# A change to a kernel

A Trainium2 kernel in raw Bass. Each change is traced through the code before it is run; then its result is given, and at the end why.

## The inputs

From the reference program:

~~~python
D_MODEL = 1024
BATCH = 1
SEQ = 512
DEPTH = 1
CTX_LEN = 256
GRID_W = 64
RET_W = D_MODEL // 2
RET_HEADS = 4
RET_HEAD_DIM = RET_W // RET_HEADS
FOURIER_W = D_MODEL - RET_W
FOURIER_GROUPS = 4
FOURIER_GROUP_DIM = FOURIER_W // FOURIER_GROUPS
MIX_W = RET_W + FOURIER_W
IN_W = 4 * RET_W + FOURIER_W
D_FF = ((8 * D_MODEL // 3 + 127) // 128) * 128
CONV_WIDTH = 3
CHUNK = 128
ROPE_BASE = 10000.0
NORM_EPS = 1e-6
N_MOD = 6
CONV_WIDTH_2 = D_MODEL // 2
CONV_KERNEL = 31
N_HEADS = 8
HEAD_DIM = 64
ATT_WIDTH = N_HEADS * HEAD_DIM
N_BRANCH = 2
D_FF_2 = -(-8 * D_MODEL // (3 * 256)) * 256
IN_COLS = 2 * CONV_WIDTH_2 + 3 * ATT_WIDTH + N_BRANCH * D_MODEL
Q_BLOCK = 128
EPS = 1e-6
_drawn_inputs = setup_inputs
def setup_inputs(seed=0):
    out = dict(first_inputs(seed))
    for name, value in second_inputs(seed + 1).items():
        if name != "x":
            out[name + "_2"] = value
    return out
def setup_inputs(seed=0):
    import zlib
    import numpy as np
    out = dict(_drawn_inputs(seed))
    spreads = {}
    factors = {'conv_b': 5.012,
     'pre_mix_g_2': 5.974,
     'post_mix_g_2': 6.766,
     'pre_ffn_g_2': 16.84,
     'post_ffn_g_2': 29.122,
     'conv_b_2': 8.0,
     'conv_ln_g_2': 29.369,
     'conv_ln_b_2': 28.141}
    for name, (base, spread) in spreads.items():
        noise = np.random.default_rng([zlib.crc32(name.encode()), seed]).standard_normal(out[name].shape)
        drawn = base * np.exp(spread * noise) if base else spread * noise
        out[name] = __import__('jax').numpy.asarray(drawn.astype(out[name].dtype))
    for name, factor in factors.items():
        out[name] = (out[name] * factor).astype(out[name].dtype)
    return out
~~~

## The kernel

This version passes the check below. Parts that the changes do not touch are left out, as marked.

~~~python
from contextlib import ExitStack
import numpy as np
import concourse.bass as bass
from concourse import mybir
P = 128
D, L, LC = 1024, 512, 256
KT = D // P
TT, TC = L // P, LC // P
HEADS, HD = 4, 128
RET = HEADS * HD
GROUPS = 4
FF = ((8 * D // 3 + 127) // 128) * 128
FT = FF // P
ROW = 64
NH2, HD2 = 8, 64
CW = 512
CT = CW // P
TAPS = 31
EPS = 1e-6
CH = 2048
NEG = -1e30
C_KV, C_Q, C_F, C_DFT, C_G = 0, 4, 6, 8, 10
C_OUT = 12
C_UP = 16
C_DOWN = C_UP + FT
C_U = C_DOWN + 12
# ... lines 27 to 29 left out
C_UP2 = C_O + 4
# ... lines 31 to 39 stand in the diff
VAT = {}
_at = 0
for _n, _w in VECS:
    VAT[_n] = _at
    _at += _w
NV = _at
B_OUT, B_UP = 0, KT
# ... lines 47 to 52 left out
SHIFT_AT, SCALE_AT, GATE_AT = {1: 8, 2: 32, 3: 56}, {1: 16, 2: 40, 3: 64}, {0: 0, 1: 24, 2: 48, 3: 72}
Z_BANKS = (0, 1, 2, 3, 6, 7)
# ... lines 55 to 61 stand in the diff
    stack = ExitStack()
    with stack:
        KB = 1024
        base = [(nc.sbuf_base + 31) // 32 * 32]
        def fix(name, shape, dt=F):
            size = int(np.prod(shape[1:])) * 4
            t = nc.alloc_sbuf_tensor_at(name, shape, dt, offset=base[0])
            base[0] += (size + 31) // 32 * 32
            return t
        def over(name, shape, at, dt=F):
            return nc.alloc_sbuf_tensor_at(name, shape, dt, offset=int(at))
        vec = fix("vec", [P, NV])
# ... lines 74 to 90 stand in the diff
        H0 = base[0]
# ... lines 92 to 98 stand in the diff
        vF = over("vF", [P, TT, RET], U + 16 * KB)
# ... lines 100 to 103 left out
        sH, sL = over("sH", [P, 2, HEADS, P], U + 48 * KB, R), over("sL", [P, 2, HEADS, P], U + 52 * KB, R)
# ... lines 105 to 111 stand in the diff
        csqacc = over("csqacc", [P, LC], U + 96 * KB)
# ... lines 113 to 116 left out
        csdH, csdL = over("csdH", [P, 256], U + 93.5 * KB, R), over("csdL", [P, 256], U + 94.5 * KB, R)
# ... lines 118 to 127 left out
        mixH, mixL = over("mixH", [P, KT, L], U + 32 * KB, R), over("mixL", [P, KT, L], U + 48 * KB, R)
        GH, GL = over("GH", [P, FT, L], U, R), over("GL", [P, FT, L], U + 44 * KB, R)
        tmp1 = over("tmp1", [P, 4, L], U)
        tA, tB = over("tA", [P, 2, L], U + 88 * KB), over("tB", [P, 2, L], U + 92 * KB)
# ... lines 132 to 135 left out
        v2F = over("v2F", [P, TT, CW], U + 48 * KB)
# ... lines 137 to 151 stand in the diff
            def __getattr__(self, name):
                if name not in sems:
                    sems[name] = stack.enter_context(nc.semaphore(name))
# ... lines 155 to 158 left out
        ada_in = [stack.enter_context(nc.semaphore(f"ada_half{i}_in")) for i in range(2)]
        def v(name, i, n=1):
            return vec[:, VAT[name] + i:VAT[name] + i + n]
        def step(n, of):
            return 1 if n < of - 1 else 17 - of
        def done(c, n, of):
            return 16 * c + (n + 1 if n < of - 1 else 16)
# ... lines 166 to 179 left out
            def link(self, ins):
                self.n += 1
                ins.then_inc(self.sem, 1)
                self.eng.wait_ge(self.sem, self.n if self.extra is None else self.extra + self.n)
            def enter(self, i, per):
                self.extra, self.start, self.per = i * per, self.n, per
            def leave(self, passes):
                assert self.n - self.start == self.per, self.n - self.start
                self.n, self.extra = self.start + passes * self.per, None
        @block.sync
# ... lines 190 to 196 stand in the diff
                    for j in range(2):
                        half = slice(j * KT // 2, (j + 1) * KT // 2)
                        sp.dma_start(xT[:, half, :], x_t[:, half, :]).then_inc(s.x_in, 16)
            sp.dma_start(csd_in[:, :], csd).then_inc(s.csd_in, 16)
# ... lines 201 to 242 stand in the diff
# ... lines 243 to 265 left out
        def _(act):
            A = nc.scalar.activation
            own = Chain(act, s.act_own)
            def split_hi(c, slot, first=False):
                act.wait_ge(raw_in[slot], c * 8 + 16 - 8 * slot)
                if not first:
                    act.wait_ge(s.mm_done, 16 * c - 16)
                A(WH[:, slot, :], raw[:, slot, :], ACT.Copy).then_inc(s.hi_done, 1)
# ... lines 274 to 314 left out
            for d in range(2):
                for h in range(HEADS):
                    A(zeta[:, d, h, :], v("mpos", d * TC, TC), ACT.Exp,
# ... lines 318 to 330 stand in the diff
# ... lines 331 to 470 left out
            out_norm_square(0, C_OUT)
# ... lines 472 to 490 stand in the diff
                split_hi(C_U + i + 1, (i + 1) % 2)
                act.wait_ge(s.mm_done, done(C_U + i, 1, 2))
# ... lines 493 to 570 left out
        def _(dve):
            V = nc.vector
            TT_, TS, STT = V.tensor_tensor, V.tensor_scalar, V.scalar_tensor_tensor
            own = Chain(dve, s.dve_own)
# ... lines 575 to 603 stand in the diff
# ... lines 604 to 622 left out
            own.link(TT_(lg[:, 0, :], lg[:, 0, :], lg[:, 1, :], sub))
# ... lines 624 to 637 stand in the diff
                STT(gm[:, j, :], mod0[:, 8:16, j], 1.0, v("g0", 0, KT), add, mult).then_inc(s.mod0_ready, 1)
# ... lines 639 to 661 left out
            for p in range(2):
# ... lines 663 to 668 left out
                for tt in range(TC):
# ... lines 670 to 672 left out
                    for d in range(2):
                        for h in range(2):
                            ins = TS(kctmp[:, d, P * h:P * h + P], bank[2 + tt][:, P * h:P * h + P],
                                     zeta[:, d, 2 * p + h, tt:tt + 1], None, mult)
# ... lines 677 to 683 stand in the diff
                    V.tensor_copy(vF[:, 2 * n:2 * n + 2, 256 * p:256 * p + 256],
                                  bank[n][:, :].rearrange("p (t e) -> p t e", t=2)).then_inc(s.v_read, 1)
# ... lines 686 to 692 stand in the diff
                own.link(TS(decay[h % 2][:, :], bandT[:, :], lg[:, 1, HEADS + h:HEADS + h + 1], None, mult))
                STT(decay[h % 2][:, :], bandT[:, :], lg[:, 0, h:h + 1], decay[h % 2][:, :], mult, ALU.min)\
                    .then_inc(s.decay_arg, 1)
            for p in range(2):
                split_lo(C_Q + p + 1, 1 - p)
                for n in range(2):
                    rope_tile(2 * p + n, qtmp, bank[n], qH, qL, 2 * p + n, done(C_Q + p, n, 2), s.q_swap, s.q_sum,
                              s.q_hi, s.q_lo)
                    if p and n == 0:
                        dve.wait_ge(s.band_in, 16)
# ... lines 703 to 709 stand in the diff
# ... lines 710 to 723 left out
            for i in range(TT * HEADS + 1):
# ... lines 725 to 742 left out
# ... lines 743 to 749 stand in the diff
                    i = 2 * p + n
                    dve.wait_ge(s.f_hi, i + 1)
                    TT_(fL[:, i, :], bank[2 + n][:, :], fH[:, i, :], sub).then_inc(s.f_lo, 1)
# ... lines 753 to 759 stand in the diff
# ... lines 760 to 762 left out
                    TT_(fcL[:, g % 2, 2 * n:2 * n + 2, :], bank[n][:, :].rearrange("p (t e) -> p t e", t=2),
                        fcH[:, g % 2, 2 * n:2 * n + 2, :], sub).then_inc(s.fc_lo, 1)
# ... lines 765 to 775 stand in the diff
                    dve.wait_ge(s.mix_hi, g)
                    TT_(mixL[:, 3 + g, :], bank[4 + (g - 1) % 2][:, :], mixH[:, 3 + g, :], sub).then_inc(s.mix_lo, 1)
            for p in range(2):
                split_lo(C_G + p + 1, 1 - p)
                for n in range(2):
                    i = 2 * p + n
                    dve.wait_ge(s.g_silu, i + 1)
# ... lines 783 to 789 stand in the diff
            def out_tile(m, n):
                dve.wait_ge(s.ysq_ready, m * KT + n + 1)
                TS(yT[:, n, :], bank[n % 4][:, :], gp[:, n:n + 1], None, mult).then_inc(s.bank_free, 1)
                if 1 <= n < KT - 1:
                    if n > 1:
                        dve.wait_ge(s.ysq_used, 6 * m + n - 1)
                    TT_(sqacc[:, :], sqacc[:, :], scratch[:, n % 2, :], add).then_inc(s.ysq_used, 1)
            def add_and_norm(m, free0):
# ... lines 798 to 804 stand in the diff
# ... lines 805 to 810 left out
# ... lines 811 to 822 stand in the diff
            def down_phase(m, c0, free0, skip):
                post_gain(m)
                for p in range(4):
# ... lines 826 to 883 stand in the diff
# ... lines 884 to 896 left out
            for c0, ready in ((C_K2, s.k2_hi), (C_V2, s.mm_done), (C_Q2, s.q2_hi)):
                for i in range(4):
# ... lines 899 to 910 left out
                    ins.then_inc(s.bank_free, 1)
# ... lines 912 to 917 stand in the diff
                    own.link(TS(rstd[:, :], bank[6][:, :], 1.0 / CW, None, mult))
# ... lines 919 to 978 left out
        def _(pe):
# ... lines 980 to 984 left out
            def have(c):
                pe.wait_ge(s.lo_done, c + 1)
            def wblock(slot, k, a, b):
                return WH[:, slot, 256 * k + a:256 * k + b], WL[:, slot, 256 * k + a:256 * k + b]
            def project(o, slot, n, src_h, src_l, ks, start=True, stop=True, ready=None):
                for x, (kb, k) in enumerate(ks):
                    if ready is not None:
                        pe.wait_ge(ready[0], ready[1] + x + 1)
                    wh, wl = wblock(slot, kb, P * n, P * n + P)
                    ins = mm3(o, wh, wl, src_h[:, k, :], src_l[:, k, :], start and x == 0, stop and x == len(ks) - 1)
                return ins
            def project_pair(slot, src_h, src_l, ks, ready, of):
                for x, (kb, k) in enumerate(ks):
                    pe.wait_ge(ready[0], ready[1] + x + 1)
                    for n in range(2):
                        wh, wl = wblock(slot, kb, P * n, P * n + P)
                        ins = mm3(bank[n][:, :], wh, wl, src_h[:, k, :], src_l[:, k, :], x == 0, x == len(ks) - 1)
# ... lines 1002 to 1038 stand in the diff
                    mm(bank[6][:, 0:LC], ones[:, :], csqacc[:, :], start=True, stop=True).then_inc(s.cstat_done, 1)
# ... lines 1040 to 1048 stand in the diff
                have(c)
# ... lines 1050 to 1068 left out
                for tt in range(TC):
# ... lines 1070 to 1075 left out
                    for k in range(KT):
                        pe.wait_ge(s.hc_lo, k + 1)
                        wh, wl = wblock(slot, k, 0, 256)
# ... lines 1079 to 1085 stand in the diff
                    if b < 2:
# ... lines 1087 to 1089 left out
                    for half in range(2):
                        hh, hl = (hH, hL) if b < 2 else (hcH, hcL)
                        tt = 2 * b + half if b < 2 else half
                        for k in range(KT):
                            wh, wl = wblock(slot, k, 0, 256)
                            ts = slice(P * tt, P * tt + P)
# ... lines 1096 to 1102 stand in the diff
# ... lines 1103 to 1106 left out
                    project(bank[n][:, :], p, n, hH, hL, ALL).then_inc(s.mm_done, step(n, 2))
# ... lines 1108 to 1114 stand in the diff
                    pe.wait_ge(s.oroot_ready, h)
                mm(bank[1][:, :], ones[:, :], scratch[:, 1, :], start=True, stop=True).then_inc(s.ostat_done, 1)
# ... lines 1117 to 1145 left out
            for p in range(2):
                have(C_F + p)
                for n in range(2):
# ... lines 1149 to 1151 left out
                        pe.wait_ge(s.cross_read, HEADS)
# ... lines 1153 to 1159 stand in the diff
            for g in range(GROUPS + 1):
# ... lines 1161 to 1190 left out
            for p in range(2):
                have(C_G + p)
                for n in range(2):
                    if p:
                        pe.wait_ge(s.g_silu, n + 1)
# ... lines 1196 to 1202 stand in the diff
                pe.wait_ge(s.ysq_ready, (m + 1) * KT)
                mm(bank[4][:, :], ones[:, :], scratch[:, 1, :], start=False, stop=True).then_inc(s.ystat_done, 1)
            def x_stats(m):
                for k in range(KT):
                    pe.wait_ge(s.xsq_ready, (m - 1) * KT + k + 1)
                    mm(bank[5][:, :], ones[:, :], squares[k % 4], start=(k == 0), stop=(k == KT - 1))\
# ... lines 1209 to 1215 stand in the diff
                        t = 2 * p + n
                        if free0 + t >= 4:
                            free(free0 + t)
                        else:
                            pe.wait_ge(s.g_silu, 4)
                        if p:
# ... lines 1222 to 1232 stand in the diff
                for p in range(4):
                    for j in range(3):
# ... lines 1235 to 1237 left out
                        for n in range(2):
# ... lines 1239 to 1243 left out
                            if j == 2:
# ... lines 1245 to 1270 stand in the diff
                for x in range(2):
                    free(B_U + 2 * i + x)
                    if i:
# ... lines 1274 to 1281 stand in the diff
# ... lines 1282 to 1291 left out
# ... lines 1292 to 1297 stand in the diff
# ... lines 1298 to 1377 left out
def tiles(w, cols):
    k = w.shape[0] // P
    return np.concatenate([w[:, c].reshape(k, P, -1) for c in cols], axis=2).transpose(1, 0, 2)
def col(i, width=P):
    return slice(i * width, (i + 1) * width)
def weight_stream(w_in, w_out, w_up, w_down, w_in2, w_conv, w_att, w_o, w_ffn_in, w_ffn_out, dft):
    out = np.zeros((N_CHUNKS, P, CH), np.float32)
    def put(c, w, cols, at=0):
# ... lines 1386 to 1421 left out
    rope = np.stack([np.concatenate([cos, cos]), np.concatenate([-sin, sin])], 1).astype(f32)
    band = (np.arange(BAND)[None, :] - np.arange(P)[:, None] - (TT - 1) * P).astype(f32)
    pos = np.broadcast_to(np.arange(1, L + 1, dtype=f32), (P, L)).copy()
    e = np.outer(np.arange(P), np.arange(P)) % P * (2 * np.pi / P)
    csd = (np.concatenate([np.cos(e), np.sin(e)], 1) / 256.0).astype(f32)
# ... lines 1427 to 1429 left out
    masks = np.stack([np.eye(P), np.where(key >= query, NEG, 0.0), np.where(key >= query, -1.0, 0.0),
                      -np.ones((P, P))], 1).astype(f32)
    return rope, band, pos, csd, dft, masks
def kernel(x, c, ctx, c_ctx, w_ada, b_ada, g_mix_pre, g_mix_post, g_ffn_pre, g_ffn_post, w_in,
# ... lines 1434 to 1440 left out
    def feature_major(a, n):
        return np.ascontiguousarray(np.asarray(a).reshape(n, KT, P).transpose(2, 1, 0))
    rope, band, pos, csd, dft, masks = tables()
    decays = np.concatenate([np.asarray(ret_decay_fwd)[0], np.asarray(ret_decay_bwd)[0]])
    m = np.arange(LC, dtype=np.float32).reshape(TC, P).T
    vecs = np.concatenate(
        [vt(c), vt(c_ctx), vt(c_2), vt(b_ada), vt(ada_b_2), vt(g_mix_pre), vt(g_mix_post), vt(g_ffn_pre),
         vt(g_ffn_post), vt(pre_mix_g_2), vt(post_mix_g_2), vt(pre_ffn_g_2), vt(post_ffn_g_2), vt(conv_w),
         vt(conv_b), vt(conv_w_2), vt(conv_b_2), vt(conv_ln_g_2), vt(conv_ln_b_2),
# ... lines 1450 to 1459 stand in the diff
    out = nc.dram_tensor("out_t", (P, KT, L), mybir.dt.float32, kind="ExternalOutput").ap()
    build(nc, out=out, **args)
    r = run_bass_kernel_spmd(nc, [arrays], core_ids=[0])
    return r.results[0]["out_t"].transpose(2, 1, 0).reshape(1, L, D)
~~~

## The check

Each version is built for the chip and then run in the instruction-level simulator with its race detector on. The run must end, and the outputs must be finite and agree with the reference within bounds. A version can fail by a data race, a semaphore race, a deadlock, NaN or inf, wrong values, a read of memory that it has not written, or a refusal by the build. The simulator fills memory that was never written with NaN and refuses most reads of bytes that still belong to an earlier tile.

## Change 1, to the kernel above

~~~diff
--- before.py
+++ after.py
@@ -31,9 +31,12 @@
 C_DOWN2 = C_UP2 + FT
 N_CHUNKS = C_DOWN2 + 12
 ADA_FIRST = 8
-ADA_LATER = 40
-JOBS_UP = 14
-JOBS_DOWN = JOBS_UP + FT // 2
+ADA_W = 1024
+ADA_GROUPS = 10
+STEPS_UP = 24
+STEPS_DOWN = STEPS_UP + FT
+STEPS_U = STEPS_DOWN + 24
+STEPS = KT * ADA_GROUPS
 VECS = [("c", KT), ("cc", KT), ("c2", KT), ("b_ada", 48), ("b_ada2", 48), ("g0", KT), ("p0", KT), ("g1", KT),
         ("p1", KT), ("g2", KT), ("p2", KT), ("g3", KT), ("p3", KT), ("cw", 3 * 2 * FT), ("cb", 2 * FT),
         ("cw2", TAPS * CT), ("cb2", CT), ("lng", CT), ("lnb", CT), ("dec", 2 * HEADS), ("mpos", 2 * TC)]
@@ -55,7 +58,7 @@
 SP_AT = (0, P, 3 * P, 6 * P)
 POOL_TILES, DVE_TILES = (2, 5), (0, 1, 3, 4, 6, 7)
 BAND = L + (TT - 1) * P
-def build(nc, weights, ada, x_t, ctx_t, vecs, rope, band, pos, csd, masks, out):
+def build(nc, weights, ada, ada_later, x_t, ctx_t, vecs, rope, band, pos, csd, masks, sel, out):
     F, R = mybir.dt.float32, mybir.dt.float32r
     ALU, ACT = mybir.AluOpType, mybir.ActivationFunctionType
     mult, add, sub = ALU.mult, ALU.add, ALU.subtract
@@ -74,17 +77,17 @@
         ones = fix("ones", [P, P])
         csil = fix("csil", [P, KT, 2])
         csil2 = fix("csil2", [P, KT])
-        csil_up = fix("csil_up", [P, FT // 2, KT])
         rstd = fix("rstd", [P, L])
         scratch = fix("scratch", [P, 2, L])
-        ada_acc = fix("ada_acc", [P, 2, 256])
+        ada_acc = fix("ada_acc", [P, ADA_W])
+        quarter = fix("quarter", [P, ADA_GROUPS * 32])
+        selT = fix("selT", [P, 32])
         mod0 = fix("mod0", [P, 16, 2])
-        mod = fix("mod", [P, 2 * ADA_LATER])
+        mod = fix("mod", [P, KT * ADA_GROUPS])
         gm = fix("gm", [P, 2, KT])
         gp = fix("gp", [P, KT])
         lg = fix("lg", [P, 3, 2 * HEADS])
         eps = fix("eps", [P, 1])
-        ident2 = fix("ident2", [2, 2])
         zeta = fix("zeta", [P, 2, HEADS, TC])
         base[0] = (base[0] + 1023) // 1024 * 1024
         xT = fix("xT", [P, KT, L])
@@ -92,7 +95,7 @@
         hH, hL = fix("hH", [P, KT, L], R), fix("hL", [P, KT, L], R)
         raw = fix("raw", [P, 2, CH])
         WH, WL = fix("WH", [P, 2, CH], R), fix("WL", [P, 2, CH], R)
-        ada_half = fix("ada_half", [P, 2, CH // 2])
+        ada_half = fix("ada_half", [P, 2, ADA_W])
         U = base[0]
         adaf = over("adaf", [P, ADA_FIRST, CH], U)
         kH, kL = over("kH", [P, HEADS, L], U, R), over("kL", [P, HEADS, L], U + 8 * KB, R)
@@ -105,7 +108,6 @@
         hcH, hcL = over("hcH", [P, KT, LC], U + 56 * KB, R), over("hcL", [P, KT, LC], U + 64 * KB, R)
         qtmp = over("qtmp", [P, 4, L], U + 56 * KB)
         kcH, kcL = over("kcH", [P, TC, 2, 256], U + 72 * KB, R), over("kcL", [P, TC, 2, 256], U + 76 * KB, R)
-        m0row = over("m0row", [2, 16 * P], U + 64 * KB)
         csd_in = over("csd_in", [P, 256], U + 72 * KB)
         ctxT = over("ctxT", [P, KT, LC], U + 76 * KB)
         vcH, vcL = over("vcH", [P, TC, 256], U + 80 * KB, R), over("vcL", [P, TC, 256], U + 82 * KB, R)
@@ -137,15 +139,15 @@
         gates = over("gates", [P, 16, L], U + 64 * KB)
         mgH, mgL = over("mgH", [P, KT, L], U + 64 * KB, R), over("mgL", [P, KT, L], U + 80 * KB, R)
         spH = (over("spH0", [P, 1280], H0, R), over("spH1", [P, 1280], U + 96 * KB, R))
-        spL = (over("spL0", [P, 1280], H0 + 5 * KB, R), over("spL1", [P, 1280], U + 101 * KB, R))
+        spL = (over("spL0", [P, 1280], H0 + 5 * KB, R), over("spL1", [P, 1280], U + 58 * KB, R))
         atF = over("atF", [P, 4, L], H0 + 10 * KB)
         maskR = over("maskR", [P, 4, P], U + 56 * KB, R)
         sptmp = over("sptmp", [P, 2, L], H0 + 20 * KB)
         spF = over("spF", [P, 2, L], H0 + 24 * KB)
-        mask_in = over("mask_in", [P, 4, P], U + 58 * KB)
-        lnsq = over("lnsq", [P, CT, L], U + 96 * KB)
+        mask_in = over("mask_in", [P, 4, P], U + 101 * KB)
+        lnsq = over("lnsq", [P, CT, L], U)
         cH, cL = over("cH", [P, CT, L], U, R), over("cL", [P, CT, L], U + 8 * KB, R)
-        assert U + 106 * KB <= nc.sbuf_usable_end, (U, nc.sbuf_usable_end)
+        assert U + 103.5 * KB <= nc.sbuf_usable_end, (U, nc.sbuf_usable_end)
         bank = [stack.enter_context(nc.psum_tensor(f"bank{i}", [P, 512], F)) for i in range(8)]
         sems = {}
         class Sems:
@@ -190,7 +192,6 @@
         def _(sp):
             sp.dma_start(vec[:, :], vecs).then_inc(s.vec_in, 16)
             sp.dma_start(ctxT[:, :, :], ctx_t).then_inc(s.ctx_in, 16)
-            sp.dma_start(ident2[:, :], masks[0:2, 0, 0:2]).then_inc(s.ident2_in, 16)
             for i in range(ADA_FIRST):
                 sp.dma_start(adaf[:, i, :], ada[i]).then_inc(adaf_in[i], 16)
                 if i == 1:
@@ -201,42 +202,47 @@
             for j in range(2):
                 sp.dma_start(raw[:, j, :], weights[j]).then_inc(raw_in[j], 16)
             for j in range(2):
-                sp.dma_start(ada_half[:, j, :], ada[ADA_FIRST, :, j * (CH // 2):(j + 1) * (CH // 2)])\
-                    .then_inc(ada_in[j], 16)
+                sp.dma_start(ada_half[:, j, :], ada_later[j]).then_inc(ada_in[j], 16)
+            sp.dma_start(selT[:, :], sel).then_inc(s.sel_in, 16)
             sp.dma_start(ropeT[:, :, :], rope).then_inc(s.rope_in, 16)
             sp.dma_start(bandT[:, :], band).then_inc(s.band_in, 16)
             sp.dma_start(posT[:, :], pos).then_inc(s.pos_in, 16)
             def load_chunk(c, slot):
                 sp.wait_ge(s.lo_done, c - 1)
                 sp.dma_start(raw[:, slot, :], weights[c]).then_inc(raw_in[slot], 16)
-            def load_half_job(a, j):
-                sp.wait_ge(s.ada_read, 2 * a + (j - 1))
-                sp.dma_start(ada_half[:, j, :], ada[a + ADA_FIRST, :, j * (CH // 2):(j + 1) * (CH // 2)])\
-                    .then_inc(ada_in[j], 16)
-            def load_job(a):
-                for j in range(2):
-                    load_half_job(a, j)
-            job = 1
-            for c in range(2, C_UP + 3):
+            def load_step(a):
+                sp.wait_ge(s.ada_read, a - 1)
+                sp.dma_start(ada_half[:, a % 2, :], ada_later[a]).then_inc(ada_in[a % 2], 16)
+            for c in range(2, C_OUT):
                 load_chunk(c, c % 2)
-                if c == 2 or c - 2 in (C_DFT + 1, C_G):
-                    continue
-                load_job(job)
-                job += 1
-            assert job == JOBS_UP + 1, job
+                if c == C_G + 1:
+                    load_step(16)
+                    load_step(17)
+                elif c not in (2, C_G):
+                    load_step(2 * c - 4)
+                    load_step(2 * c - 3)
+            load_chunk(C_OUT, C_OUT % 2)
+            for c in range(C_OUT + 1, C_OUT + 4):
+                load_chunk(c, c % 2)
+                load_step(2 * (c - C_OUT) + 16)
+                load_step(2 * (c - C_OUT) + 17)
+            for c in range(C_UP, C_UP + 2):
+                load_chunk(c, c % 2)
+                load_step(STEPS_UP + c - C_UP)
+            load_chunk(C_UP + 2, 0)
             load_chunk(C_UP + 3, 1)
-            with sp.Fori(0, FT // 2) as i:
-                for j in range(2):
-                    load_chunk(2 * i + (C_UP + 4 + j), j)
-                    load_half_job(i + JOBS_UP + 1, j)
-            load_job(JOBS_DOWN + 1)
-            with sp.Fori(0, 6) as i:
-                for j in range(2):
-                    load_chunk(2 * i + (C_DOWN + 4 + j), j)
-                    load_job(2 * i + (JOBS_DOWN + 2 + j))
-            load_chunk(C_DOWN + 16, 0)
-            load_job(ADA_LATER - 1)
-            load_chunk(C_DOWN + 17, 1)
+            for t in range(FT):
+                load_chunk(C_UP + 4 + t, t % 2)
+                load_step(STEPS_UP + 2 + t)
+            for q in range(12):
+                load_step(STEPS_DOWN + 2 + 2 * q)
+                load_step(STEPS_DOWN + 3 + 2 * q)
+                load_chunk(C_DOWN + 4 + q, q % 2)
+            for i in range(4):
+                for a in range(STEPS_U + 2 + 3 * i, min(STEPS_U + 5 + 3 * i, STEPS)):
+                    load_step(a)
+                if i < 2:
+                    load_chunk(C_U + 4 + i, i % 2)
             sp.wait_ge(s.mm_done, 16 * C_U)
             sp.dma_start(mask_in[:, :, :], masks).then_inc(s.mask_in, 16)
             with sp.Fori((C_DOWN + 18) // 2, (C_MERGE + 2) // 2) as i:
@@ -318,13 +324,9 @@
                       scale=lg[:, 0, d * HEADS + h:d * HEADS + h + 1]).then_inc(s.zeta_exp, 1)
             act.wait_ge(s.xstat_done, 1)
             inverse_root(rstd[:, :], bank[5][:, :], 1.0 / D, s.xroot_ready)
-            for q in range(4):
-                act.wait_ge(s.mod0_sum, 2 * q + 2)
-                A(m0row[:, 4 * P * q:4 * P * (q + 1)], bank[q][0:2, :], ACT.Copy).then_inc(s.mod0_row, 1)
-                if q == 2:
-                    act.wait_ge(s.csd_in, 16)
-                    A(csdH[:, :], csd_in[:, :], ACT.Copy).then_inc(s.csd_hi, 1)
-                    split_hi(0, 0, True)
+            act.wait_ge(s.csd_in, 16)
+            A(csdH[:, :], csd_in[:, :], ACT.Copy).then_inc(s.csd_hi, 1)
+            split_hi(0, 0, True)
             act.wait_ge(s.mod0_ready, 2)
             norm_hi(0, tmp0, hH, L, s.norm_mul, s.h_hi, lambda k: mod0[:, k, 0:1])
             norm_hi(0, tmp0, hcH, LC, s.cnorm_mul, s.hc_hi, lambda k: mod0[:, k, 1:2])
@@ -472,19 +474,17 @@
             next_norm(1)
             act.preload_act_table(ACT.Silu)
             split_hi(C_UP + 1, 1)
-            with act.Fori(0, FT // 2) as i:
-                for j in range(2):
-                    for x, tmp in enumerate((tA, tB)):
-                        act.wait_ge(s.mm_done, 32 * i + done(C_UP + j, x, 2))
-                        w = VAT["cw"] + 2 * FT + x * FT + j
-                        b = VAT["cb"] + x * FT + j
-                        A(tmp[:, j, :], bank[2 * j + x][:, :], ACT.Identity, bias=vec[:, bass.ds(2 * i + b, 1)],
-                          scale=vec[:, bass.ds(2 * i + w, 1)]).then_inc(s.conv_mid, 1)
-                    split_hi(2 * i + (C_UP + j + 2), j)
-                    act.wait_ge(s.bank_free, 4 * i + (B_UP + 2 * j + 1))
-                    A(tA[:, j, :], tA[:, j, :], ACT.Silu).then_inc(s.ffn_silu, 1)
-                    act.wait_ge(s.ffn_mul, 2 * i + j + 1)
-                    A(GH[:, bass.ds(2 * i + j, 1), :], tB[:, j:j + 1, :], ACT.Copy).then_inc(s.ffn_hi, 1)
+            for t in range(FT):
+                j = t % 2
+                for x, tmp in enumerate((tA, tB)):
+                    act.wait_ge(s.mm_done, done(C_UP + t, x, 2))
+                    A(tmp[:, j, :], bank[2 * j + x][:, :], ACT.Identity, bias=v("cb", x * FT + t),
+                      scale=v("cw", 2 * FT + x * FT + t)).then_inc(s.conv_mid, 1)
+                split_hi(C_UP + t + 2, j)
+                act.wait_ge(s.bank_free, B_UP + 2 * t + 1)
+                A(tA[:, j, :], tA[:, j, :], ACT.Silu).then_inc(s.ffn_silu, 1)
+                act.wait_ge(s.ffn_mul, t + 1)
+                A(GH[:, t, :], tB[:, j, :], ACT.Copy).then_inc(s.ffn_hi, 1)
             down_square(1, C_DOWN, 0)
             next_norm(2)
             for i in range(4):
@@ -575,29 +575,34 @@
             def split_lo(c, slot):
                 dve.wait_ge(s.hi_done, c + 1)
                 TT_(WL[:, slot, :], raw[:, slot, :], WH[:, slot, :], sub).then_inc(s.lo_done, 1)
-            def ada_half_job(a, slot, half, c_col):
-                dve.wait_ge(ada_in[half], 16 * a + 16)
-                for k in range(4):
-                    w = ada_half[:, half, 256 * k:256 * k + 256]
-                    if half == k == 0:
-                        ins = TS(ada_acc[:, slot, :], w, c_col(0), None, mult)
-                    else:
-                        ins = STT(ada_acc[:, slot, :], w, c_col(4 * half + k), ada_acc[:, slot, :], mult, add)
-                    if k < 3:
-                        own.link(ins)
-                    else:
-                        ins.then_inc(s.ada_read, 1)
-                        dve.wait_ge(s.ada_read, 2 * a + (half + 1))
-            def ada_job(a, slot, c_col, first=False):
-                if not first:
-                    dve.wait_ge(s.ada_summed, a - 1)
-                for half in range(2):
-                    ada_half_job(a, slot, half, c_col)
             ada_next = [0]
-            def ada_now():
+            def ada_step():
                 a = ada_next[0]
                 ada_next[0] += 1
-                ada_job(a, a % 2, (lambda k: csil[:, k, 0:1]) if a < 16 else (lambda k: csil2[:, k:k + 1]), a < 2)
+                group, k = divmod(a, KT)
+                w = ada_half[:, a % 2, :]
+                c_col = csil[:, k, 0:1] if group < 4 else csil2[:, k:k + 1]
+                dve.wait_ge(ada_in[a % 2], 16 * (a // 2) + 16)
+                if k == 0:
+                    TS(ada_acc[:, :], w, c_col, None, mult).then_inc(s.ada_read, 1)
+                    return
+                if k == 1 and group:
+                    dve.wait_ge(s.ada_read, a)
+                elif k > 1 or group:
+                    dve.wait_ge(s.ada_read, a)
+                else:
+                    dve.wait_ge(s.ada_read, 1)
+                ins = STT(ada_acc[:, :], w, c_col, ada_acc[:, :], mult, add)
+                if k < KT - 1:
+                    ins.then_inc(s.ada_read, 1)
+                    return
+                own.link(ins)
+                own.link(V.transpose(w, ada_acc[:, :]))
+                V.tensor_reduce(quarter[:, 32 * group:32 * group + 32], w.rearrange("p (b i) -> p b i", i=32),
+                                mybir.AxisListType.X, add).then_inc(s.ada_read, 1)
+            def ada_steps(n):
+                for _ in range(n):
+                    ada_step()
             def norm_lo(m, tmp, src, width, hi, lo, shift, gain, mul_s, hi_s, lo_s, root=rstd):
                 for k in range(KT + 2):
                     if k < KT:
@@ -624,14 +629,12 @@
             TS(lg[:, 1, :], lg[:, 0, :], -1.0, None, mult)
             TS(lg[:, 2, :], lg[:, 0, :], float(L + 1), None, mult).then_inc(s.lg_ready, 1)
             dve.wait_ge(s.csil_ready, 3)
-            for i in range(FT // 2):
-                own.link(V.tensor_copy(csil_up[:, i, :], csil[:, :, 0] if JOBS_UP + i < 16 else csil2[:, :]))
             dve.wait_ge(s.zeta_exp, 2 * HEADS)
             own.link(TS(zeta[:, :, :, :], zeta[:, :, :, :], HD ** -0.5, None, mult))
             dve.wait_ge(s.csd_hi, 1)
             TT_(csdL[:, :], csd_in[:, :], csdH[:, :], sub).then_inc(s.csd_lo, 1)
             split_lo(0, 0)
-            dve.wait_ge(s.mod0_done, 4)
+            dve.wait_ge(s.mod0_sum, ADA_FIRST)
             for j in range(2):
                 b3 = bank[4][:, 0:32].rearrange("p (n j) -> p n j", j=2)
                 own.link(TT_(mod0[:, :, j], b3[:, :, j], v("b_ada", 0, 16), add))
@@ -677,7 +680,7 @@
                     ins.then_inc(s.kc_scaled, 1)
                     dve.wait_ge(s.kc_hi, 2 * p + tt + 1)
                     TT_(kcL[:, tt, :, :], kctmp[:, :, :], kcH[:, tt, :, :], sub).then_inc(s.kc_lo, 1)
-                ada_now()
+                ada_steps(2)
                 split_lo(2 * p + 2, 0)
                 for n in range(2):
                     dve.wait_ge(s.mm_done, done(2 * p + 1, n, 3))
@@ -686,7 +689,7 @@
                 dve.wait_ge(s.vc_hi, p + 1)
                 TT_(vcL[:, :, :], bank[2][:, :].rearrange("p (t e) -> p t e", t=2), vcH[:, :, :], sub)\
                     .then_inc(s.vc_lo, 1)
-                ada_now()
+                ada_steps(2)
             def decay_args(h):
                 if h >= 2:
                     dve.wait_ge(s.a_mul, TT * (h - 1))
@@ -703,7 +706,7 @@
                         decay_args(0)
                 if p == 0:
                     states_lo(1)
-                    ada_now()
+                    ada_steps(2)
             def cross(h):
                 dve.wait_ge(s.cross_done, h + 1)
                 dve.wait_ge(s.xi_ready, 2 * h + 2)
@@ -743,7 +746,7 @@
                 if j == 3:
                     cross_sum(h)
             o_add(HEADS - 1)
-            ada_now()
+            ada_steps(2)
             for p in range(2):
                 split_lo(C_F + p + 1, 1 - p)
                 for n in range(2):
@@ -753,7 +756,7 @@
                     if i == 0:
                         o_scale(HEADS - 1)
                 if p == 0:
-                    ada_now()
+                    ada_steps(2)
             for g in range(GROUPS + 1):
                 for n in range(2):
                     i = 2 * g + n
@@ -765,11 +768,7 @@
                 if g == 0:
                     split_lo(C_DFT + 1, 1)
                 if g in (1, 2):
-                    a = ada_next[0]
-                    if g == 1:
-                        dve.wait_ge(s.ada_summed, a - 1)
-                    ada_half_job(a, a % 2, g - 1, lambda k: csil[:, k, 0:1])
-                    ada_next[0] += g - 1
+                    ada_steps(1)
                 if g == 3:
                     split_lo(C_G, 0)
                 if g:
@@ -783,7 +782,7 @@
                     TT_(scratch[:, i % 2, :], oT[:, i, :], scratch[:, i % 2, :], mult).then_inc(s.g_mul, 1)
                     dve.wait_ge(s.mix_hi, GROUPS + i + 1)
                     TT_(mixL[:, i, :], scratch[:, i % 2, :], mixH[:, i, :], sub).then_inc(s.mix_lo, 1)
-                ada_now()
+                ada_steps(2)
             def post_gain(m):
                 at = GATE_AT[m]
                 own.link(TT_(gp[:, :], mod[:, at:at + KT], v(f"p{m}", 0, KT), mult))
@@ -798,7 +797,7 @@
                 dve.wait_ge(s.root_ready, m + 1)
                 dve.wait_ge(s.bank_free, free0 + KT)
                 if m == 0:
-                    modulation(13, 8, 24, 2)
+                    modulation(2, 8, 24)
                 for k in DVE_TILES:
                     own.link(TT_(yT[:, k, :], yT[:, k, :], rstd[:, :], mult))
                     TT_(xT[:, k, :], xT[:, k, :], yT[:, k, :], add).then_inc(s.x_new, 1)
@@ -811,12 +810,11 @@
                 dve.wait_ge(s.xroot_ready, m + 2)
                 norm_lo(m + 1, tmp1, xT, L, hH, hL, lambda k: mod[:, SHIFT_AT[m + 1] + k:SHIFT_AT[m + 1] + k + 1],
                         lambda k: gm[:, 0, k:k + 1], s.norm_mul, s.h_hi, s.h_lo)
-            def out_phase(m, c0, free0, jobs=0):
+            def out_phase(m, c0, free0, steps=(0, 0, 0, 0)):
                 post_gain(m)
                 for p in range(4):
                     split_lo(c0 + p + 1, (p + 1) % 2)
-                    for _ in range(jobs):
-                        ada_now()
+                    ada_steps(steps[p])
                     out_tile(m, 2 * p)
                     out_tile(m, 2 * p + 1)
                 add_and_norm(m, free0)
@@ -826,58 +824,52 @@
                     for j in range(3):
                         if 3 * p + j != skip:
                             split_lo(c0 + 3 * p + j + 1, (3 * p + j + 1) % 2)
-                        a = JOBS_DOWN + 3 * p + j
                         if m == 1:
-                            ada_job(a, (a + 1) % 2, lambda k: csil2[:, k:k + 1])
+                            ada_steps(2)
+                            if 3 * p + j == 4:
+                                modulation(4, 40, 48)
                     out_tile(m, 2 * p)
                     out_tile(m, 2 * p + 1)
                 add_and_norm(m, free0)
-            def modulation(summed, a, b, read):
-                dve.wait_ge(s.ada_summed, summed)
+            mod_n = [0]
+            def modulation(summed, a, b):
+                mod_n[0] += 1
+                dve.wait_ge(s.mod_summed, summed)
                 bias = v("b_ada", 16 + a, b - a) if b <= 32 else v("b_ada2", a - 32, b - a)
                 TT_(mod[:, a:b], bank[7][:, a:b], bias, add).then_inc(s.mod_read, 1)
-                dve.wait_ge(s.mod_read, read)
-            modulation(9, 0, 8, 1)
-            out_phase(0, C_OUT, B_OUT, 1)
-            assert ada_next[0] == JOBS_UP, ada_next
+                dve.wait_ge(s.mod_read, mod_n[0])
+            modulation(1, 0, 8)
+            out_phase(0, C_OUT, B_OUT, (2, 1, 1, 0))
+            assert ada_next[0] == STEPS_UP, ada_next
             split_lo(C_UP + 1, 1)
-            with dve.Fori(0, FT // 2) as i:
-                own.enter(i, 2 * (2 + 3))
-                for j in range(2):
-                    views = []
-                    for x, tmp in enumerate((tA, tB)):
-                        views.append((tmp[:, j, :].rearrange("p (r c) -> p r c", c=ROW),
-                                      bank[2 * j + x][:, :].rearrange("p (r c) -> p r c", c=ROW),
-                                      VAT["cw"] + x * FT + j))
-                    for x, (t, b, w) in enumerate(views):
-                        dve.wait_ge(s.conv_mid, 4 * i + (2 * j + x + 1))
-                        own.link(STT(t[:, :, 1:ROW], b[:, :, 0:ROW - 1], vec[:, bass.ds(2 * i + w, 1)],
-                                     t[:, :, 1:ROW], mult, add))
-                    for x, (t, b, w) in enumerate(views):
-                        STT(t[:, :, 0:ROW - 1], b[:, :, 1:ROW], vec[:, bass.ds(2 * i + w + 4 * FT, 1)],
-                            t[:, :, 0:ROW - 1], mult, add).then_inc(s.bank_free, 1)
-                    split_lo(2 * i + (C_UP + j + 2), j)
-                    dve.wait_ge(s.bank_free, 4 * i + (B_UP + 2 * j + 2))
-                    dve.wait_ge(s.ffn_silu, 2 * i + (j + 1))
-                    TT_(tB[:, j, :], tA[:, j, :], tB[:, j, :], mult).then_inc(s.ffn_mul, 1)
-                    if j == 0:
-                        dve.wait_ge(s.ada_summed, i + JOBS_UP)
-                    ada_half_job(i + JOBS_UP, 1, j, lambda k: csil_up[:, bass.ds(i, 1), k])
-                    dve.wait_ge(s.ffn_hi, 2 * i + (j + 1))
-                    TT_(GL[:, bass.ds(2 * i + j, 1), :], tB[:, j:j + 1, :], GH[:, bass.ds(2 * i + j, 1), :], sub)\
-                        .then_inc(s.ffn_lo, 1)
-            own.leave(FT // 2)
-            modulation(JOBS_DOWN - 1, 24, 32, 3)
-            modulation(JOBS_DOWN - 1, 32, 48, 4)
+            for t in range(FT):
+                j = t % 2
+                views = []
+                for x, tmp in enumerate((tA, tB)):
+                    views.append((tmp[:, j, :].rearrange("p (r c) -> p r c", c=ROW),
+                                  bank[2 * j + x][:, :].rearrange("p (r c) -> p r c", c=ROW), x * FT + t))
+                for x, (to, b, w) in enumerate(views):
+                    dve.wait_ge(s.conv_mid, 2 * t + x + 1)
+                    own.link(STT(to[:, :, 1:ROW], b[:, :, 0:ROW - 1], v("cw", w), to[:, :, 1:ROW], mult, add))
+                for x, (to, b, w) in enumerate(views):
+                    STT(to[:, :, 0:ROW - 1], b[:, :, 1:ROW], v("cw", w + 4 * FT), to[:, :, 0:ROW - 1], mult, add)\
+                        .then_inc(s.bank_free, 1)
+                split_lo(C_UP + t + 2, j)
+                dve.wait_ge(s.bank_free, B_UP + 2 * t + 2)
+                dve.wait_ge(s.ffn_silu, t + 1)
+                TT_(tB[:, j, :], tA[:, j, :], tB[:, j, :], mult).then_inc(s.ffn_mul, 1)
+                ada_steps(1)
+                dve.wait_ge(s.ffn_hi, t + 1)
+                TT_(GL[:, t, :], tB[:, j, :], GH[:, t, :], sub).then_inc(s.ffn_lo, 1)
+            modulation(3, 24, 32)
+            modulation(3, 32, 40)
             down_phase(1, C_DOWN, B_DOWN, 0)
             for i in range(4):
                 split_lo(C_U + i + 1, (i + 1) % 2)
                 dve.wait_ge(s.u_sig, i + 1)
                 TT_(uT[:, i, :], bank[2 * (i % 2)][:, :], scratch[:, i % 2, :], mult).then_inc(s.bank_free, 2)
-                a = JOBS_DOWN + 12 + i
-                if a < ADA_LATER:
-                    ada_job(a, (a + 1) % 2, lambda k: csil2[:, k:k + 1])
-            modulation(ADA_LATER, 48, 80, 5)
+                ada_steps(min(3, STEPS - ada_next[0]))
+            assert ada_next[0] == STEPS, ada_next
             conv_n = [0]
             def conv_taps(count):
                 for _ in range(count):
@@ -912,6 +904,8 @@
             for p in range(8):
                 split_lo(C_GATES + p + 1, (p + 1) % 2)
                 conv_taps(11)
+                if p == 1:
+                    modulation(5, 48, 80)
                 if p == 6:
                     assert conv_n[0] == TAPS * CT
                     dve.wait_ge(s.lnsum_done, 1)
@@ -1002,37 +996,23 @@
                         if x == len(ks) - 1:
                             ins.then_inc(s.mm_done, step(n, of))
             ALL = [(k, k) for k in range(KT)]
-            ada_next = [0]
-            def ada_sum(a, slot, col):
-                pe.wait_ge(s.ada_read, 2 * a + 2)
-                for j in range(2):
-                    ins = mm(bank[7][:, col(j)], ada_acc[:, slot, P * j:P * j + P], ones[:, 0:1], start=True, stop=True,
-                             skip_group_check=True)
-                ins.then_inc(s.ada_summed, 1)
-            def ada_now():
-                a = ada_next[0] - 1
-                ada_next[0] += 1
-                if a < 0:
-                    return
-                if a == 9:
-                    pe.wait_ge(s.mod_read, 1)
-                ada_sum(a, a % 2, lambda j: slice(2 * a + j, 2 * a + j + 1))
+            def mod_sum(first, groups):
+                pe.wait_ge(s.ada_read, KT * (first + groups))
+                for q in range(4):
+                    at = 32 * first + q
+                    ins = mm(bank[7][32 * q:32 * q + 32, KT * first:KT * (first + groups)], selT[:, :],
+                             quarter[:, at:at + 32 * groups - 3:4], start=True, stop=True, skip_group_check=True)
+                ins.then_inc(s.mod_summed, 1)
             pe.wait_ge(s.ones_ready, 1)
             pe.wait_ge(s.csil_ready, 2)
-            def mod0_turn(q):
-                pe.wait_ge(s.mod0_row, q + 1)
-                if q == 0:
-                    pe.wait_ge(s.ident2_in, 16)
-                for j in range(4):
-                    t = 4 * q + j
-                    ins = mm(bank[4][:, 2 * t:2 * t + 2], m0row[:, P * t:P * t + P], ident2[:, :], start=True,
-                             stop=True, skip_group_check=True)
-                ins.then_inc(s.mod0_done, 1)
             for c in range(ADA_FIRST):
                 pe.wait_ge(adaf_in[c], 16)
-                for k in range(KT):
-                    ins = mm(bank[c // 2][0:2, 256 * (c % 2):256 * (c % 2) + 256], csil[:, k, :],
-                             adaf[:, c, 256 * k:256 * k + 256], start=(k == 0), stop=(k == KT - 1))
+                for j in range(2):
+                    t = 2 * c + j
+                    for k in range(KT):
+                        at = 256 * k + P * j
+                        ins = mm(bank[4][:, 2 * t:2 * t + 2], adaf[:, c, at:at + P], csil[:, k, :], start=(k == 0),
+                                 stop=(k == KT - 1), skip_group_check=True)
                 ins.then_inc(s.mod0_sum, 1)
                 if c == 0:
                     pe.wait_ge(s.csq_used, KT - 1)
@@ -1040,9 +1020,6 @@
                 if c == 2:
                     pe.wait_ge(s.xsq0_used, KT - 1)
                     mm(bank[5][:, :], ones[:, :], sqacc[:, :], start=True, stop=True).then_inc(s.xstat_done, 1)
-                if c >= 3 and c % 2:
-                    mod0_turn(c // 2 - 1)
-            mod0_turn(3)
             have(0)
             for p in range(2):
                 slot, c = 0, 2 * p
@@ -1079,7 +1056,6 @@
                         ts = slice(P * tt, P * tt + P)
                         ins = mm3(bank[2 + tt][:, 0:256], hcH[:, k, ts], hcL[:, k, ts], wh, wl, k == 0, k == KT - 1)
                     ins.then_inc(s.mm_done, step(2 + tt, 4))
-                ada_now()
                 slot, c = 1, 2 * p + 1
                 have(c)
                 for b in range(3):
@@ -1096,7 +1072,6 @@
                             ins = mm3(bank[b][:, 256 * half:256 * half + 256], hh[:, k, ts], hl[:, k, ts], wh, wl,
                                       k == 0, k == KT - 1)
                     ins.then_inc(s.mm_done, step(b, 3))
-                ada_now()
             for p in range(2):
                 have(C_Q + p)
                 for n in range(2):
@@ -1108,7 +1083,6 @@
                 if p == 0:
                     pe.wait_ge(s.kc_lo, 4)
                     states(1)
-                ada_now()
             def o_stat(h):
                 pe.wait_ge(s.osq_ready, h + 1)
                 if h:
@@ -1153,7 +1127,6 @@
                     project(bank[2 + n][:, :], p, n, hH, hL, ALL).then_inc(s.mm_done, step(n, 2))
                     if p == n == 0:
                         o_stat(HEADS - 1)
-                ada_now()
             have(C_DFT)
             pe.wait_ge(s.csd_lo, 1)
             pe.wait_ge(s.oroot_ready, HEADS)
@@ -1196,7 +1169,8 @@
                     else:
                         pe.wait_ge(s.fc_lo, 2 * GROUPS)
                     project(bank[n][:, :], p, n, hH, hL, ALL).then_inc(s.mm_done, step(n, 2))
-                ada_now()
+            pe.wait_ge(s.sel_in, 16)
+            mod_sum(0, 1)
             def out_stat(m):
                 pe.wait_ge(s.ysq_used, 6 * m + 6)
                 mm(bank[4][:, :], ones[:, :], sqacc[:, :], start=True, stop=False)
@@ -1209,7 +1183,7 @@
                         .then_inc(s.xsq_used, 1)
             def free(t):
                 pe.wait_ge(s.bank_free, t - 3)
-            def out_phase(m, c0, free0, src_h, src_l, ready, jobs=0, order=ALL):
+            def out_phase(m, c0, free0, src_h, src_l, ready, order=ALL):
                 for p in range(4):
                     have(c0 + p)
                     for n in range(2):
@@ -1222,11 +1196,9 @@
                             project(bank[t % 4][:, :], p % 2, n, src_h, src_l, order).then_inc(s.mm_done, step(n, 2))
                     if p == 0:
                         project_pair(0, src_h, src_l, order, ready, 2)
-                    for _ in range(jobs if p < 3 else 0):
-                        ada_now()
+                if m == 0:
+                    mod_sum(1, 2)
                 out_stat(m)
-                for _ in range(jobs):
-                    ada_now()
                 if m < 3:
                     x_stats(m + 1)
             def down_phase(m, c0, free0, ready):
@@ -1245,26 +1217,22 @@
                                 ins.then_inc(s.mm_done, step(n, 2))
                             elif n == 1:
                                 ins.then_inc(s.mm_done, 16)
-                        if m == 1:
-                            a = JOBS_DOWN - 1 + 3 * p + j
-                            pe.wait_ge(s.mod_read, 4)
-                            ada_sum(a, (a + 1) % 2, lambda jj: slice(2 * a + jj, 2 * a + jj + 1))
+                        if m == 1 and 3 * p + j == 3:
+                            mod_sum(5, 1)
                 out_stat(m)
                 if m < 3:
                     x_stats(m + 1)
-            out_phase(0, C_OUT, B_OUT, mixH, mixL, (s.mix_lo, 0), 1, ALL[4:] + ALL[:4])
-            with pe.Fori(0, FT // 2) as i:
-                for j in range(2):
-                    have(2 * i + (C_UP + j))
-                    for x in range(2):
-                        pe.wait_ge(s.bank_free, 4 * i + (B_UP + 2 * j + x - 3))
-                        if j:
-                            project(bank[2 + x][:, :], 1, x, hH, hL, ALL).then_inc(s.mm_done, step(x, 2))
-                    if j == 0:
-                        project_pair(0, hH, hL, ALL, (s.h_lo, KT), 2)
-                    if j == 0:
-                        pe.wait_ge(s.mod_read, 2)
-                        ada_sum(i + (JOBS_UP - 1), 1, lambda jj: bass.ds(2 * i + (2 * JOBS_UP - 2 + jj), 1))
+            out_phase(0, C_OUT, B_OUT, mixH, mixL, (s.mix_lo, 0), ALL[4:] + ALL[:4])
+            for t in range(FT):
+                j = t % 2
+                have(C_UP + t)
+                for x in range(2):
+                    free(B_UP + 2 * t + x)
+                    if t:
+                        project(bank[2 * j + x][:, :], j, x, hH, hL, ALL).then_inc(s.mm_done, step(x, 2))
+                if t == 0:
+                    project_pair(0, hH, hL, ALL, (s.h_lo, KT), 2)
+            mod_sum(3, 2)
             down_phase(1, C_DOWN, B_DOWN, s.ffn_lo)
             for i in range(4):
                 have(C_U + i)
@@ -1274,8 +1242,6 @@
                         project(bank[2 * (i % 2) + x][:, :], i % 2, x, hH, hL, ALL).then_inc(s.mm_done, step(x, 2))
                 if i == 0:
                     project_pair(0, hH, hL, ALL, (s.h_lo, 2 * KT), 2)
-                a = JOBS_DOWN + 11 + i
-                ada_sum(a, (a + 1) % 2, lambda jj: slice(2 * a + jj, 2 * a + jj + 1))
             for c0, free0 in ((C_K2, B_K2), (C_V2, B_V2), (C_Q2, B_Q2)):
                 for i in range(4):
                     c, n = c0 + i // 2, i % 2
@@ -1292,6 +1258,7 @@
                     else:
                         ins = project(bank[i][:, :], c % 2, n, hH, hL, ALL)
                     ins.then_inc(s.mm_done, step(n, 2))
+            mod_sum(6, 4)
             for i in range(16):
                 if i % 2 == 0:
                     have(C_GATES + i // 2)
@@ -1450,10 +1417,12 @@
          np.broadcast_to(decays, (P, 2 * HEADS)), LC - 1 - m, m], axis=1)
     stream = weight_stream(*(np.asarray(w)[0] for w in (w_in, w_out, w_up, w_down, w_in_2, w_conv_out_2,
                                                         w_att_out_2, w_o_2, w_ffn_in_2, w_ffn_out_2)), dft)
-    ada = np.stack([tiles(np.asarray(w)[0], [col(i, 256)]).reshape(P, CH) for w in (w_ada, ada_w_2)
-                    for i in range(24)])
-    arrays = {"weights": stream, "ada": ada, "x_t": feature_major(x, L), "ctx_t": feature_major(ctx, LC),
-              "vecs": vecs, "rope": rope, "band": band, "pos": pos, "csd": csd, "masks": masks}
+    ada = np.stack([tiles(np.asarray(w_ada)[0], [col(i, 256)]).reshape(P, CH) for i in range(ADA_FIRST)])
+    later = np.concatenate([np.asarray(w_ada)[0][:, 2 * D:], np.asarray(ada_w_2)[0]], axis=1)
+    ada_later = later.reshape(KT, P, ADA_GROUPS, ADA_W).transpose(2, 0, 1, 3).reshape(STEPS, P, ADA_W)
+    arrays = {"weights": stream, "ada": ada, "ada_later": ada_later, "x_t": feature_major(x, L), "ctx_t": feature_major(ctx, LC),
+              "vecs": vecs, "rope": rope, "band": band, "pos": pos, "csd": csd, "masks": masks,
+              "sel": np.tile(np.eye(32, dtype=np.float32), (4, 1))}
     arrays = {k: np.ascontiguousarray(a) for k, a in arrays.items()}
     nc = bacc.Bacc("TRN2", target_bir_lowering=False, num_devices=1, dynamic_dma_scratch_size=1024)
     args = {k: nc.dram_tensor(k, a.shape, mybir.dt.float32, kind="ExternalInput").ap() for k, a in arrays.items()}
~~~

### Trace

1. Diff in order.
   - Constants: ADA_W 1024, 10 groups, 80 steps (STEPS_UP 24, STEPS_DOWN 46, STEPS_U 70).
   - Buffers: `csil_up`, `ident2` and `m0row` go; `ada_acc` becomes [P,1024]; `quarter` and `selT` are new. `spL1` moves to U+58K, `mask_in` to U+101K, `lnsq` to U. The assert becomes U+103.5K.
   - SP: load order rebuilt with `load_step`.
   - ACT: the `m0row` copies go, and the FFN loop is unrolled.
   - DVE: `ada_step` (accumulate, transpose, reduce), `modulation` renumbered, FFN loop unrolled.
   - PE: `mod_sum` into bank 7, mod0 computed directly into bank 4, FFN loop unrolled.
   - Host: `ada` is cut to 8 tiles; `ada_later` and `sel` are added.

2. Space. Small fixed buffers before: vec 2048, ones 512, csil 64, csil2 32, csil_up 352, rstd 2048, scratch 4096, ada_acc 2048, mod0 128, mod 320, gm 64, gp 32, lg 96, eps 32, ident2 32, zeta 64, which is 11968 bytes. After: minus 352 and 32, plus 2048, 1280 and 128, which is 15040. The growth is exactly 3072, so rounding to 1024 moves U by exactly 3 KiB. Fixed tiles after it take 16+32+16+32+8 = 104 KiB. With a base near 0, U goes from 116 to 119 KiB and the asserted end from 222 to 222.5 KiB. Active SBUF is 224 KiB; the scratch here is 1024 bytes, leaving about 223. The sum fits by half a KiB, provided the base takes nothing beyond that scratch. If the scratch lies at the bottom, the end is 223.5 of 224.

3. Overlays. `mask_in` takes 101..103K, `spH1` 96..101K, `maskR` 56..58K, `spL1` 58..63K, `v2F` ends at 56K, `gates` starts at 64K. None of these collide. `lnsq` shares U..8K with `cH`. The variance must be summed from `lnsq` before the normalised value that feeds `cH` exists, which orders that pair by dataflow. Other tenants declared in the omitted overlay lines cannot be read, so those moves stay partly open.

4. mod0. For c=0, j=0: `bank[4][:, 0:2]` = adaf[:, 0, 256k:256k+128].T @ csil[:, k, :], k=0..7. For c=7, j=1: columns 30:32. Groups run one after another, so the bank-wide bit clearing of `start` hits no open sum. The DVE waits `mod0_sum` >= 8, attached to the last matmul of each c. Can `adaf` (U..64K) be overwritten early? The writers of tmp0 and hcH follow the DVE wait or ACT's `mod0_ready` wait. ACT's early `split_hi(0, 0, True)` writes only WH slot 0. Nothing touches adaf early.

5. One group of `ada_step`. k=0: TS writes `ada_acc`, ada_read 1. k=1 waits 1, k=2 waits 2, and k=7 waits 7. k=7 links the STT, links the transpose into `w`, then reduces with ada_read 8. Step 8 overwrites `ada_acc` without a wait on ada_read. Its only outstanding reader could be the transpose, and `own.link(V.transpose(w, ada_acc[:, :]))` has already waited for that. Step 9 waits 9, covering the step-8 write. The Trainium skill warns that same-engine read-after-write needs a semaphore; every such pair here has one.

6. Is `w` refilled too soon, since it now holds the transpose? `load_step(a)` waits ada_read >= a-1, meaning step a-2 complete. For a=9 that is 8, reached at the reduce. `ada_in[a % 2]` waits 16*(a//2)+16: a=0 gives 16, a=9 gives 80 (fifth load of slot 1), a=79 gives 640 (fortieth). Only one load per slot semaphore is in flight.

7. Arithmetic. The DVE transpose works on 32x32 blocks, so w[32q+i, 32b+r] = acc[32q+r, 32b+i]. The reduce gives quarter[32q+i, 32g+b] = the sum over that quarter's 32 rows for feature 32b+i. `selT` stacks four identities, adding the four quarters. `mod_sum` with q picks b = q+4n, which is feature 128n+32q+m, landing at partition 32q+m, column 8g+n. That is the layout `mod` needs. First=6, groups=4, q=3: start 195, stop 320, 32 columns, inside 320. M=32, K=128, output starts 0/32/64/96 are column tiles the skill allows; operands are SBUF fp32 and output is PSUM. Each quadrant gets its own `start`.

8. w_ada columns from 2D (4096) plus ada_w_2 (6144) make 10 groups of 1024; transpose (2,0,1,3) makes step = 8*group+k. Groups 0..3 use `csil`, the rest `csil2`. The biases for 0..32 and 32..80 match.

9. DVE step count: 8 in the K/V loop, 10 after Q, 12, 14 in F, 16 in DFT, 20 in G, 24 after (2,1,1,0); then 22 to 46, 24 to 70, and 3+3+3+1 to 80. Both asserts hold.

10. SP against DVE, early. c=3 needs split 1, then steps 2,3 need steps 0,1. The DVE does steps 0,1, split 2, steps 2,3. c=4 needs split 2 and brings 4,5, needed after split 3. c=9 brings 14,15 after 12,13; g=0 needs only chunk 9. c=11 brings 16,17 after g=1,2. c=15 brings 22,23 after 20,21. c=16 brings 24 after 22; c=17 brings 25 after 23. No circular need.

11. SP, late. FFN t: chunk 20+t needs split 18+t, step 26+t needs step 24+t, both in DVE trip t; t=21 gives chunk 41, step 47. Down q=0: steps 48,49 need 46,47, then chunk 42 needs split 40, which the DVE does before consuming 48. q=11: steps 70,71 need 68,69, chunk 53 needs split 51 (U, i=0). Steps 72..74 need 70..72, all in i=0. Chunk 54 needs split 52; 75 needs 73. Chunk 55 needs split 53; 78 needs 76. 79 is the last. The later chunk loop starts at 56, matching.

12. Bank 7 order. mod_sum(1,2) waits ada_read 24, reached after `modulation(1, 0, 8)` waited for its own read. mod_sum(3,2) waits 40, after the 8..24 read; mod_sum(5,1) waits 48, after 24..40; mod_sum(6,4) waits 80, after 40..48. `mod_summed` reaches 1..5 and the DVE waits 1, 2, 3, 3, 4, 5. Does the DVE block PE at down index 4? Its split 43 needs only PE chunk 41, and mod_sum(5,1) directly follows that chunk. That wait is met. The final read is at gates p=1, before DVE releases later gate chunks, so PE cannot run far ahead into `Z_BANKS`. The gate loop's own bank choice is omitted.

13. First uses: gate 1 (24), shift 2 (32), scale 2 (40) and gate 2 (48) all follow their modulations on the DVE queue. ACT reads shifts only behind DVE products.

14. FFN unroll. Bank wait for t=0, x=0 is B_UP-3, for t=1, x=1 it is B_UP, for t=21 B_UP+39+x, equal to the old expressions. Taps use xFT+t, +2FT, +4FT. ACT reuses `tB[:, j]` at t+2 only after ffn_mul t+2, which follows the GL subtraction of t on DVE. The order holds.

15. Weighing. No printed line gives a race, hang or wrong index. The riskiest new access is the transpose into the DMA slot; `sp.wait_ge(s.ada_read, a - 1)` closes it. What remains is the half-KiB space margin, omitted tenants of U..8K and 60..63K, and the builder's view of `transpose` and `tensor_reduce` operands. A pass is forecast.

Verdict before the run: it passes the check (chance of passing: 77 in 100).

### Result

The version passed the check. It also gave the right result on a Trainium2 chip.

## Why change 1 passed

A near version deadlocked:

~~~text
DeadlockException: Deadlock detected!
simulate(): machine quiescent with 7 timeline(s) still parked — deadlock:
  Core 0: SP waits for DVE, DVE waits for SP.
  The program has branches, so an instruction said to be still to come may never run.
  Core 0: SP is stuck at I-410 (DMACopy, kernel.py:212): lo_done (Sem120) is 52 and must be >= 53. DVE I-3183 (TensorTensor, kernel.py:577) would add 1, but comes 1 instruction after I-3181, where DVE is stuck; 37 more instructions would add to it.
[cut]
~~~

From that version to this one:

~~~diff
--- before.py
+++ after.py
@@ -240,8 +240,8 @@
                 load_chunk(C_DOWN + 4 + q, q % 2)
             for i in range(4):
+                for a in range(STEPS_U + 2 + 3 * i, min(STEPS_U + 5 + 3 * i, STEPS)):
+                    load_step(a)
                 if i < 2:
                     load_chunk(C_U + 4 + i, i % 2)
-                for a in range(STEPS_U + 2 + 3 * i, min(STEPS_U + 5 + 3 * i, STEPS)):
-                    load_step(a)
             sp.wait_ge(s.mm_done, 16 * C_U)
             sp.dma_start(mask_in[:, :, :], masks).then_inc(s.mask_in, 16)
~~~

The place that the near version broke is the load order on the SP queue for the U phase. DVE runs `split_lo(C_U + i + 1, ...)` and then `ada_steps(min(3, STEPS - ada_next[0]))`. Trip i=0 splits chunk 51 and takes steps 70, 71 and 72. Steps 70 and 71 were loaded in the down loop; 72 was not.

`load_chunk(54, ...)` waits for `lo_done` >= 53, which needs the split of chunk 52 in trip i=1, behind step 72. The passing version issues `load_step(a)` for 72, 73 and 74 first. Their waits are `ada_read` >= 71, 72 and 73, all met within trip 0. Only then does SP wait for chunk 54.

The near version put `load_chunk(C_U + 4 + i, i % 2)` first. Its message fits: SP stuck with `lo_done` 52 and "must be >= 53", so split 51 was done and 52 was not. Step 72 has k=0, a single TS, which agrees with DVE standing just before the TensorTensor that would add 1. The message does not name DVE's semaphore; `ada_in[0]` for step 72 is the likely one.

The deciding rule comes from the code: SP blocks in issue order, so no load may wait on work that needs a load queued behind it. The chip run also gave the right result.

The trace in hindsight. Step 11 decided it: "Steps 72..74 need 70..72, all in i=0" and "Chunk 54 needs split 52" are exactly the order whose reversal deadlocked. It did not point out that the opposite order would close a cycle, and step 15 gave the transpose slot as the riskiest access instead.

The net 3072 bytes, the step totals 24, 46, 70 and 80, and the 32 columns from 195 recount correctly.

Steps 3, 4 and 12 lean on left-out lines: other overlay tenants, the `tmp0` writer and the gate loop's banks. The pass settles, for the simulator, the space margin, the builder's acceptance of `transpose` and `tensor_reduce`, and those overlays. The correct chip result supports the same for that run.

To carry over. When a change interleaves two load streams on one in-order queue, check for each blocking load that the consumer can reach the awaited increment using only loads issued before it, and do so at each phase boundary where the steps per trip change.
